# A change to a kernel

A Trainium2 kernel in raw Bass. Each change is traced through the code before it is run; then its result is given, and at the end why.

## The inputs

From the reference program:

~~~python
D_MODEL = 1024
BATCH = 1
SEQ = 256
DEPTH = 2
CHUNK = 64
N_MEM = 256
NORM_EPS = 1e-6
NEG_BIG = -1e30
GATE_CLIP = 60.0
MIX_WIDTH = D_MODEL
POOL_WIDTH = MIX_WIDTH // 2
POOL_WINDOWS = (2, 4, 8, 16)
POOL_GROUPS = len(POOL_WINDOWS)
POOL_GROUP_DIM = POOL_WIDTH // POOL_GROUPS
REC_WIDTH = MIX_WIDTH - POOL_WIDTH
REC_EXPAND = 128
REC_HEADS = REC_WIDTH // REC_EXPAND
REC_HEAD_DIM = REC_WIDTH // REC_HEADS
ATT_HEADS = 16
ATT_HEAD_DIM = MIX_WIDTH // ATT_HEADS
BAND_CHUNKS = 8
BAND = (BAND_CHUNKS + 1) * CHUNK
REL_CLIP = 256
MEM_HEADS = 4
MEM_HEAD_DIM = D_MODEL // MEM_HEADS
FF_DIM = 4 * D_MODEL
N_EVEN = (DEPTH + 1) // 2
N_ODD = DEPTH // 2
N_A_LAYERS = DEPTH // 2
N_B_LAYERS = DEPTH - N_A_LAYERS
HEAD_DIM = 64
SB_HEADS = D_MODEL // HEAD_DIM
SWA_Q_HEADS = D_MODEL // HEAD_DIM
SWA_KV_HEADS = 4
SWA_GROUP = SWA_Q_HEADS // SWA_KV_HEADS
WINDOW = 128
Q_BLOCK = 128
D_FF = 2816
ROPE_THETA = 10000.0
RMS_EPS = 1e-6
FFN_RES_SCALE = 0.5
def setup_inputs(seed=0):
    out = dict(first_inputs(seed))
    for name, value in second_inputs(seed + 1).items():
        if name != "x":
            out[name + "_2"] = value
    return out
def setup_inputs(seed=0):
    import zlib
    import numpy as np
    out = dict(_drawn_inputs(seed))
    spreads = {}
    factors = {'rec_out_gain': 2.774,
     'rel_bias': 4.163,
     'ffn1_norm_2': 8.0,
     'mix_norm_2': 8.0,
     'ffn2_norm_2': 8.0,
     'kv_norm_2': 8.0,
     'swa_sinks_2': 200.0,
     'final_norm_2': 23.749}
    for name, (base, spread) in spreads.items():
        noise = np.random.default_rng([zlib.crc32(name.encode()), seed]).standard_normal(out[name].shape)
        drawn = base * np.exp(spread * noise) if base else spread * noise
        out[name] = __import__('jax').numpy.asarray(drawn.astype(out[name].dtype))
    for name, factor in factors.items():
        out[name] = (out[name] * factor).astype(out[name].dtype)
    return out
~~~

## The kernel

This version passes the check below. Parts that the changes do not touch are left out, as marked.

~~~python
from contextlib import ExitStack
import numpy as np
import concourse.bass as bass
from concourse import mybir
P = 128
S = 256
TB = S // P
D = 1024
KT = D // P
CH = 256
RAW = 3
RING = 3
AHEAD = RING - 1
EPS = 1e-6
# ... lines 15 to 17 left out
FF = 4096
DFF = 2816
LEVELS = (64, 32, 16, 8, 4, 2, 1)
# ... lines 21 to 29 stand in the diff
CONTEXTS_BEHIND = {6: (0,), 7: (1,), 9: (2,), 10: (3,), 11: (4,), 12: (5,), 13: (6, 7)}
class Counts:
    def __init__(self, norm, rms, xn, turned, x, y, chunk, copied, hid, hid_hi, up, head, ctx, rot, front, summed, added):
        self.norm, self.rms, self.xn, self.turned, self.x, self.y = norm, rms, xn, turned, x, y
        self.chunk, self.copied, self.added = chunk, copied, added
        self.hid, self.hid_hi, self.up, self.head, self.ctx, self.rot, self.front, self.summed = hid, hid_hi, up, head, ctx, rot, front, summed
def constants():
# ... lines 37 to 42 left out
    for m in LEVELS:
        half = (i // m) % 2
# ... lines 45 to 49 left out
        same = (i[:, None] // (2 * m)) == (i[None, :] // (2 * m))
# ... lines 51 to 71 left out
    half = 32
# ... lines 73 to 86 left out
def build(nc, a, out):
# ... lines 88 to 97 left out
    def sem(name):
        return ctx.enter_context(nc.semaphore(name))
    with ctx:
        raw = sb("raw", [P, RAW, 2048])
        w_hi = sb("w_hi", [P, RING, 2048], f32r)
        w_lo = sb("w_lo", [P, RING, 2048], f32r)
        x = sb("x", [P, TB, D])
        xn = sb("xn", [P, TB, D])
# ... lines 106 to 110 left out
        gain = sb("gain", [P, 2, D])
        ident = sb("ident", [P, P])
        zeros = sb("zeros", [P, 512], bf16)
        stat = sb("stat", [P, 8, 2 * N_NORMS])
        eps = sb("eps", [P, 3])
# ... lines 116 to 118 left out
        Y = ctx.enter_context(nc.psum_tensor("Y", [P, 4, 512], f32))
        C = ctx.enter_context(nc.psum_tensor("C", [P, 4, 512], f32))
        used = [0]
        def room(cols, start=None):
# ... lines 123 to 133 left out
        scores = room(3 * 4 * P)
# ... lines 135 to 146 left out
        pool_c = [both[0].rearrange(flat), fall[0]]
        pooled = both[1]
        mem_x = tiles(arena[:, 4 * TB * 512:4 * TB * 512 + TB * D], TB)
# ... lines 150 to 156 stand in the diff
        SEEN = 3 * P
        SINKED = SEEN + 2
        front = room(2 * SEEN + 4 * S)
        pr_all = room(3 * 2 * SINKED)
        pT_all = room(3 * 2 * S)
        bias = [front[:, 2 * SEEN + i * 2 * S:2 * SEEN + (i + 1) * 2 * S] for i in range(2)]
# ... lines 163 to 190 left out
        chunk_done = sem("chunk_done")
# ... lines 192 to 196 left out
        squared = sem("squared")
        guessed = sem("guessed")
        x_ready = sem("x_ready")
        xn_ready = sem("xn_ready")
# ... lines 201 to 207 stand in the diff
        gate_summed, up_summed = sem("gate_summed"), sem("up_summed")
        front_ready, front_turned, front_hi = sem("front_ready"), sem("front_turned"), sem("front_hi")
        hid_hi = sem("hid_hi")
        hid_lo = sem("hid_lo")
        act_seq = sem("act_seq")
        dve_seq = sem("dve_seq")
        tokens_in = [sem(f"tokens_in{b}") for b in range(TB)]
        mem_in, ident_in = sem("mem_in"), sem("ident_in")
        setup = sem("setup")
        out_done = sem("out_done")
# ... lines 218 to 298 left out
        gain_rows = [ng[0, 0], a["mem_norm_gain"], *(ng[0, i] for i in range(1, 6)), *(ng[1, i] for i in range(6)),
                     a["ffn1_norm_2"][0], a["mix_norm_2"][0], a["ffn2_norm_2"][0], a["kv_norm_2"],
                     a["ffn1_norm_2"][1], a["mix_norm_2"][1], a["ffn2_norm_2"][1], a["final_norm_2"]]
        net = [("norm", "at"), ("even_cols", even_cols, even_to), ("even",), ("rows", "w_out_ab", 0),
# ... lines 303 to 321 left out
        N_REL, N_GLU = FF // CH, DFF // CH
# ... lines 323 to 349 left out
        before, so_far = [], dict(norm=0, rms=0, xn=0, turned=0, x=0, y=0, chunk=0, copied=0, hid=0,
# ... lines 351 to 360 left out
        for s, at in before:
# ... lines 362 to 411 left out
        def _(sp):
            def load(src, slot, at, first=False):
                if not first:
                    sp.wait_ge(lo_split, at - RAW + 1)
                sp.dma_start(raw[:, slot, :].rearrange("p (k n) -> p k n", k=src.shape[1]), src) \
                    .then_inc(loaded[slot], 16)
            def load_halves(src, n):
# ... lines 419 to 425 stand in the diff
                n = at.chunk
                if s[0] in ("mem_att", "even_cols", "kv_cols", "meanwhile"):
                    for i, spec in enumerate(s[1]):
# ... lines 429 to 432 left out
                        if s[0] == "even_cols" and i == RAW:
                            sp.dma_start(mem_x, a["mem"][0].rearrange("(b p) d -> p b d", p=P)).then_inc(mem_in, 16)
# ... lines 435 to 447 left out
                elif s[0] == "relu_ff":
                    l, end = s[1], n + 2 * N_REL - 1
                    load(col("w_ff1", l, 0), n % RAW, n)
                    with nc.sync.Fori(0, (N_REL - 1) // 3) as t:
                        for j in range(3):
                            up, down = n + 1 + 2 * j, n + 2 + 2 * j
# ... lines 454 to 456 left out
                elif s[0] == "swiglu":
                    wi, wo, l, end = s[1] + "_w_in_2", s[1] + "_w_out_2", s[2], n + 3 * N_GLU - 1
                    load(col(wi, l, 0), n % RAW, n)
                    load(col(wi, l, N_GLU), (n + 1) % RAW, n + 1)
                    with nc.sync.Fori(0, (N_GLU - 1) // 2) as t:
                        for j in range(2):
                            gate = n + 2 + 3 * j
                            load(col(wi, l, j + 1, t * (2 * CH)), gate % RAW, t * 6 + gate)
                            load(col(wi, l, N_GLU + j + 1, t * (2 * CH)), (gate + 1) % RAW, t * 6 + (gate + 1))
# ... lines 466 to 483 stand in the diff
                for b, (first, end) in enumerate(blocks):
                    p = probs[k % 3][:, :, first:end]
                    share = a_stat[:, 2, 4 * k + b:4 * k + 4:2][:, :, None].broadcast_to([P, 2, end - first])
                    last = nc.gpsimd.tensor_tensor(p, p, share, ALU.mult)
                last.then_inc(probs_scaled, 2)
            for s, at in before:
                if s[0] == "even_cols":
                    pool.wait_ge(half_hi, HALVED)
                if s[0] in ("norm", "post", "even_cols", "meanwhile", "kv_cols") and s != ("norm", "same") and at.norm > 0:
                    for i in range(at.norm, at.norm + (2 if s[0] == "meanwhile" else 1)):
                        if i >= 2:
                            pool.wait_ge(*gain_done[i - 2])
                        pool.dma_start(gain[:, i % 2, :], gain_rows[i].partition_broadcast(P)).then_inc(gains_in[i % 2], 16)
                if s[0] == "even_cols":
                    pool.dma_start(lb, a["rec_lb_logits"][0].partition_broadcast(P)).then_inc(lb_in, 16)
                    pool.wait_ge(chunk_done, at.chunk + 2)
                    for i in range(2):
                        pool.dma_start(pool_c[i], a["pool"][:, i * 4 * S:(i + 1) * 4 * S]).then_inc(pool_in, 16)
                    pool.wait_ge(chunk_done, at.chunk + 4)
# ... lines 503 to 507 left out
                elif s[0] == "kv_cols":
                    pool.wait_ge(x_ready, at.x)
# ... lines 510 to 513 left out
                elif s[0] == "swa":
# ... lines 515 to 519 left out
                    pool.wait_ge(x_ready, at.x)
# ... lines 521 to 525 left out
                    def times_cos(c):
# ... lines 527 to 532 left out
                        nc.gpsimd.tensor_tensor(tiles(rot[0], 2), halves(qT, c), cos, ALU.mult).then_inc(by_cos, 1)
# ... lines 534 to 543 left out
                elif s[0] == "att" and s[1] == "band":
                    pool.wait_ge(x_ready, at.x)
                    for i in range(2):
                        nc.gpsimd.memset(tiles(bias[i], 2)[64:P, :, 192:S], NEG).then_inc(bias_masked, 1)
# ... lines 548 to 562 left out
                elif s[0] == "att":
                    pool.wait_ge(x_ready, at.x)
# ... lines 565 to 567 left out
                    nc.gpsimd.tensor_scalar(unseen_b[:], mask[:, 0:P], -1.0, -NEG, ALU.add, ALU.mult).then_inc(unseen_ready, 1)
                    nc.gpsimd.tensor_copy(ident_b[:], ident[:]).then_inc(unseen_ready, 1)
        @block.scalar
        def _(act):
            seq = [0]
            def again(ins):
                seq[0] += 1
                ins.then_inc(act_seq, 1)
                act.wait_ge(act_seq, seq[0])
            def exp_and_ln():
                nc.scalar.preload_act_table_set("natural_log_exp_and_others")
            def hi(n, t=None):
# ... lines 580 to 583 left out
                if n >= RING:
                    act.wait_ge(chunk_done, step(6, n - RING + 1))
                nc.scalar.activation(w_hi[:, n % RING, :], raw[:, n % RAW, :], ACT.Copy).then_inc(hi_split, 1)
            def hi_front(n):
                act.wait_ge(half_in[n], 16)
                nc.scalar.activation(w_hi[:, n, 0:1024], raw[:, n, 0:1024], ACT.Copy).then_inc(half_hi, 1)
            def hi_back(n):
                act.wait_ge(loaded[n], 16)
                nc.scalar.activation(w_hi[:, n, 1024:2048], raw[:, n, 1024:2048], ACT.Copy).then_inc(hi_split, 1)
            def guess(src, b, at, shift=0):
                j = 2 * at.rms + b
                nc.scalar.activation(xn[:, b, :], src, ACT.Square, accum_out=stat[:, 0, j:j + 1]).then_inc(squared, 1)
                act.wait_ge(squared, j + 1 + shift)
                ln = nc.scalar.activation(stat[:, 1, j:j + 1], stat[:, 0, j:j + 1], ACT.Ln, bias=eps[:, 1:2], scale=4.0 / D)
# ... lines 598 to 605 stand in the diff
                        act.wait_ge(mem_in, 16)
                    elif at.x == 0:
                        act.wait_ge(tokens_in[b], 16)
                    else:
                        act.wait_ge(x_ready, at.x - 1 + b)
                    guess(mem_x[:, b, :] if to == "mem" else x[:, b, :], b, at)
            def norm_hi(to, at, banks, blocks=range(TB)):
                for b in blocks:
                    for h in range(2):
                        act.wait_ge(xt_ready, at.turned + 2 * b + h + 1)
                        nc.scalar.activation((mem_h if to == "mem" else at_h)[:, 4 * h:4 * h + 4, b * P:(b + 1) * P],
                                             tiles(banks[:, 2 * b + h, :], 4), ACT.Copy).then_inc(at_hi, 1)
            def x_guess(b, at, shift=0):
                act.wait_ge(x_ready, at.x - 1 + b)
                guess(x[:, b, :], b, at, shift)
            def y_guess(b, at, shift=0):
                if b == 0:
                    act.wait_ge(y_ready, at.y)
                else:
# ... lines 625 to 631 stand in the diff
                norm_hi("at", then, C, [1])
            def post_ahead(at, then, banks, late):
                y_guess(0, at)
# ... lines 635 to 638 left out
                x_guess(0, then, -1)
# ... lines 640 to 658 left out
            def post(at, behind_rows):
# ... lines 660 to 663 left out
            def copied(i, specs, to, at):
                if specs[i][3] == "W":
                    if to[i] is not None:
                        first = (i - 1) % 4
                        act.wait_ge(chunk_done, at.chunk + i + 1)
                        nc.scalar.activation(to[i], C[:, first:first + 2, :], ACT.Copy).then_inc(cols_copied, 2)
                    return
                act.wait_ge(chunk_done, at.chunk + i + 1)
                if specs is not even_cols:
                    nc.scalar.activation(to[i], two_banks(i)[:, :, 0:S], ACT.Copy).then_inc(half_copied, 1)
# ... lines 674 to 677 left out
            def part_copied(i, kind, at):
                if i == 0:
                    return
                if i == 1:
                    act.wait_ge(chunk_done, at.chunk + 2)
                    for b in range(TB):
                        nc.scalar.activation(vt[:, b, 0:512], value_banks(kind)[b], ACT.Copy).then_inc(cols_copied, 1)
# ... lines 685 to 762 left out
            def swiglu(at):
                n = at.chunk
                def gate(j, t=None):
                    step = (lambda k, v: v) if t is None else (lambda k, v: t * k + v)
                    act.wait_ge(gate_summed, step(2, at.up + j))
                    nc.scalar.activation(relu[j % 2], total[0], ACT.Silu).then_inc(cols_copied, 1)
                hi(n + AHEAD)
                act.wait_ge(chunk_done, n + 1)
                nc.scalar.activation(relu[0], Y[:, 0, :], ACT.Silu).then_inc(cols_copied, 1)
                hi(n + 1 + AHEAD)
                def three(j, t=None):
                    b = n + 2 + 3 * j + AHEAD
                    hi(b, t)
                    gate(j + 1, t)
                    if j == 0:
                        front_out(at).then_inc(front_hi, 1)
                    hi(b + 1, t)
                    hi(b + 2, t)
                three(0)
                with nc.scalar.Fori(0, GLU_TURNS) as t:
                    for j in range(1, 3):
                        three(j, t)
                for j in range(1 + 2 * GLU_TURNS, N_GLU - 1):
                    three(j)
# ... lines 787 to 797 left out
            def mem_att(specs, to, at):
                n, h0 = at.chunk, at.head
                def mem_exps(i):
# ... lines 801 to 803 left out
                    for b in range(TB):
                        j = 2 * i + b
                        last = nc.scalar.activation(pr[i % 3][:, b * S:(b + 1) * S], mem_bank(i)[:, b * S:(b + 1) * S], ACT.Exp,
                                                    bias=a_stat[:, 0, j:j + 1], scale=0.0625, accum_out=a_stat[:, 1, j:j + 1])
# ... lines 808 to 833 left out
            def exps(kind, p, at):
# ... lines 835 to 840 left out
                for h in (2 * p, 2 * p + 1):
                    act.wait_ge(scores_scaled, h0 + h + 1)
                    for b, (first, end) in enumerate(SEEN_BLOCKS if kind == "band" else ((0, P + 1), (P + 1, SINKED))):
                        j = 2 * h + b
                        last = nc.scalar.activation(probs[p % 3][:, h % 2, first:end], seen[h % 4][:, first:end], ACT.Exp, scale=-1.0,
                                                    bias=a_stat[:, 0, j:j + 1], accum_out=a_stat[:, 1, j:j + 1])
# ... lines 847 to 924 left out
            def even_cols_(specs, to, at):
                f = f_t.rearrange(flat)
                for i in range(len(specs)):
# ... lines 928 to 953 left out
                    elif i == 8:
# ... lines 955 to 961 left out
                        for g in range(4):
                            last = nc.scalar.activation(hid_pairs[0][:, g, :], Y[:, 2 + g // 2, g % 2 * S:(g % 2 + 1) * S], ACT.Copy,
                                                        scale=pscale[:, g:g + 1])
# ... lines 965 to 1026 left out
        def _(dve):
            V = nc.vector
            seq = [0]
            def again(ins):
                seq[0] += 1
                ins.then_inc(dve_seq, 1)
                dve.wait_ge(dve_seq, seq[0])
            def lo(n, t=None):
# ... lines 1035 to 1037 left out
                V.tensor_tensor(w_lo[:, n % RING, :], raw[:, n % RAW, :], w_hi[:, n % RING, :].bitcast(f32),
                                ALU.subtract).then_inc(lo_split, 1)
            def lo_part(n, i):
                dve.wait_ge(hi_split, n + 1)
                cols = slice(i * 1024, (i + 1) * 1024)
                return V.tensor_tensor(w_lo[:, n % RING, cols], raw[:, n % RAW, cols], w_hi[:, n % RING, cols].bitcast(f32), ALU.subtract)
            def lo_front(n):
                dve.wait_ge(half_hi, n + 1)
                V.tensor_tensor(w_lo[:, n, 0:1024], raw[:, n, 0:1024], w_hi[:, n, 0:1024].bitcast(f32),
                                ALU.subtract).then_inc(half_lo, 1)
            def lo_back(n):
                dve.wait_ge(hi_split, n + 1)
                V.tensor_tensor(w_lo[:, n, 1024:2048], raw[:, n, 1024:2048], w_hi[:, n, 1024:2048].bitcast(f32),
                                ALU.subtract).then_inc(lo_split, 1)
            def newton(guess, mean, scratch):
                again(V.tensor_tensor(scratch[0], guess, guess, ALU.mult))
                again(V.tensor_tensor(scratch[0], scratch[0], mean, ALU.mult))
                again(V.tensor_scalar(scratch[1], scratch[0], -0.5, 1.5, ALU.mult, ALU.add))
                again(V.tensor_tensor(scratch[2], guess, scratch[1], ALU.mult))
            def rms(b, at, shift):
                j = 2 * at.rms + b
                guess, v4, part, r = (stat[:, k, j:j + 1] for k in (2, 3, 4, 6))
# ... lines 1060 to 1065 stand in the diff
                    dve.wait_ge(first_gain_ready, 1)
                    by = Y[:, 0:2, :].rearrange(flat)
                else:
                    dve.wait_ge(gains_in[at.norm % 2], 16 * ((at.norm + 1) // 2))
                    by = gain[:, at.norm % 2, :]
                return V.scalar_tensor_tensor(xn[:, b, cols], src[:, cols], stat[:, 6, j:j + 1], by[:, cols], ALU.mult, ALU.mult)
            def norm_scale(to, at, blocks=range(TB), shift=0, parts=1):
                for b in blocks:
# ... lines 1074 to 1076 left out
                    for i in range(parts):
                        cols = slice(i * D // parts, (i + 1) * D // parts)
                        scaled(src, b, at, to == "same", cols).then_inc(xn_ready, 2 // parts)
            def norm_lo(to, at, banks, blocks=range(TB), some=range(2)):
                h, l = (mem_h, mem_l) if to == "mem" else (at_h, at_l)
                for b in blocks:
                    for k in some:
                        dve.wait_ge(at_hi, at.turned + 2 * b + k + 1)
                        part = (slice(None), slice(4 * k, 4 * k + 4), slice(b * P, (b + 1) * P))
# ... lines 1086 to 1094 stand in the diff
                    norm_lo(to, at, C, [0], [1])
                    lo_back(0)
                    norm_lo(to, at, C, [1])
# ... lines 1098 to 1105 left out
            def post_add(b):
                V.tensor_tensor(x[:, b, :], x[:, b, :], xn[:, b, :], ALU.add).then_inc(x_ready, 1)
            def post(at, behind_lo=False):
# ... lines 1109 to 1113 left out
            def post_ahead(at, then, banks, late):
# ... lines 1115 to 1126 left out
                    lo_part(then.chunk - 1 + AHEAD, 1).then_inc(lo_split, 1)
                norm_lo("at", then, banks, [1])
                if late:
# ... lines 1130 to 1135 stand in the diff
                if doubled:
                    lo_part(then.chunk - 1 + AHEAD, 0)
                    norm_scale("at", then, [1], 0, 2)
                    norm_lo("at", then, C, [1])
                    lo_part(then.chunk - 1 + AHEAD, 1).then_inc(lo_split, 1)
                    return
                lo_part(then.chunk - 1 + AHEAD, 0)
# ... lines 1143 to 1148 stand in the diff
                for i in range(n):
                    if n == 2 and i == 1:
                        added(1, to, at)
# ... lines 1152 to 1159 left out
            def add(factor, at, blocks=range(TB)):
                for b in blocks:
                    if b == 0:
                        dve.wait_ge(y_ready, at.y)
                    else:
                        dve.wait_ge(chunk_done, at.chunk)
                    V.scalar_tensor_tensor(x[:, b, :], Y[:, 2 * b:2 * b + 2, :].rearrange(flat), factor, x[:, b, :],
                                           ALU.mult, ALU.add).then_inc(x_ready, 1)
            def cols(first, n, at):
                for i in range(first, n):
                    lo(at.chunk + i + AHEAD)
            def added(i, to, at):
                dve.wait_ge(half_copied, at.added + i + 1)
                V.tensor_tensor(to[i], two_banks(i)[:, :, S:2 * S], to[i], ALU.add).then_inc(cols_added, 1)
            def part_added(i, k, kind, at):
                dve.wait_ge(half_copied, at.added + 2 * (i - 2) + k + 1)
                to, parts, size = qkv_half(i, k, kind)
                V.scalar_tensor_tensor(to, parts[1], size, to, ALU.mult, ALU.add).then_inc(cols_added, 1)
            def front_out(at, turned_hi, count):
                dve.wait_ge(turned_hi, count)
                V.tensor_tensor(hid_l[:, 0, :], Y[:, 2, :], hid_h[:, 0, :].bitcast(f32), ALU.subtract).then_inc(hid_lo, 1)
            def relu_ff(at):
                n = at.chunk
                def units(j, t=None):
                    dve.wait_ge(chunk_done, n + 2 * j if t is None else t * 6 + (n + 2 * j))
                    V.reduce_sum(tiles(total[j % 3], 2), halves_of(j % 2), X).then_inc(up_summed, 1)
                    dve.wait_ge(hid_hi, at.hid_hi + j + 1 if t is None else t * 3 + (at.hid_hi + j + 1))
                    V.tensor_tensor(hid_l[:, j % 3, :], full[j % 3], hid_h[:, j % 3, :].bitcast(f32),
                                    ALU.subtract).then_inc(hid_lo, 1)
                def last_sum(k):
# ... lines 1190 to 1192 left out
                    else:
                        dve.wait_ge(chunk_done, n + 2 * j)
                    V.reduce_sum(total[j % 3][:, k * S:(k + 1) * S], half_of_pair(j % 2, k), X).then_inc(up_summed, 1)
                def last_lo(k):
                    j, part = N_REL - 1, slice(k * S, (k + 1) * S)
                    dve.wait_ge(hid_hi, at.hid_hi + j + k + 1)
                    V.tensor_tensor(hid_l[:, j % 3, part], full[j % 3][:, part], hid_h[:, j % 3, part].bitcast(f32),
                                    ALU.subtract).then_inc(hid_lo, 1)
# ... lines 1201 to 1220 left out
            def swiglu(at):
                n = at.chunk
                def units(j, t=None):
                    step = (lambda k, v: v) if t is None else (lambda k, v: t * k + v)
                    dve.wait_ge(chunk_done, step(6, n + 3 * j + 1))
                    V.reduce_sum(tiles(total[1], 2), halves_of(1), X).then_inc(up_summed, 1)
                    dve.wait_ge(cols_copied, step(2, at.copied + j + 1))
                    dve.wait_ge(up_summed, step(2, at.summed + j))
                    up = total[1]
                    V.tensor_tensor(full[j % 2], up, relu[j % 2], ALU.mult)
                    V.tensor_tensor(hid_h[:, j % 2, :], up, relu[j % 2], ALU.mult).then_inc(up_used, 1)
                    dve.wait_ge(up_used, step(2, at.up + j))
                    V.tensor_tensor(hid_l[:, j % 2, :], full[j % 2], hid_h[:, j % 2, :].bitcast(f32),
                                    ALU.subtract).then_inc(hid_lo, 1)
                lo(n + AHEAD)
                lo(n + 1 + AHEAD)
                dve.wait_ge(chunk_done, n + 2)
                dve.wait_ge(cols_copied, at.copied + 1)
                V.tensor_tensor(full[0], Y[:, 1, :], relu[0], ALU.mult).then_inc(front_ready, 1)
                def gate(j, t=None):
                    step = (lambda k, v: v) if t is None else (lambda k, v: t * k + v)
                    dve.wait_ge(chunk_done, step(6, n + 3 * j))
                    if j >= 2:
                        dve.wait_ge(cols_copied, step(2, at.copied + j))
                    V.reduce_sum(tiles(total[0], 2), halves_of(0), X).then_inc(gate_summed, 1)
                def three(j, t=None):
                    b = n + 2 + 3 * j + AHEAD
                    lo(b, t)
                    gate(j + 1, t)
                    if j == 0:
                        front_out(at, front_hi, at.up // (N_GLU - 1) + 1)
                    lo(b + 1, t)
                    units(j + 1, t)
                    lo(b + 2, t)
                three(0)
                with nc.vector.Fori(0, GLU_TURNS) as t:
                    for j in range(1, 3):
                        three(j, t)
                for j in range(1 + 2 * GLU_TURNS, N_GLU - 1):
                    three(j)
# ... lines 1261 to 1504 left out
            def even(at):
                dve.wait_ge(chunk_done, at.chunk)
                V.tensor_copy(v_t, C[:, 0:2, :]).then_inc(v_copied, 1)
                dve.wait_ge(decays_hi, 1)
                V.tensor_tensor(f_l, tiles(f_t.rearrange(flat), 4), f_h.bitcast(f32), ALU.subtract).then_inc(decays_lo, 1)
                for l in range(2 + len(LEVELS)):
                    if l < 1 + len(LEVELS):
# ... lines 1512 to 1518 left out
                        V.tensor_tensor(by_half(both[l % 2], 1), by_half(q_d, 1), by_half(decay, 1), ALU.mult).then_inc(level_both, 1)
# ... lines 1520 to 1542 left out
                again(V.tensor_scalar(h_stat[:, 3, :], h_stat[:, 0, :], 1.0 / P, EPS, ALU.mult, ALU.add))
                newton(h_stat[:, 2, :], h_stat[:, 3, :], [h_stat[:, k, :] for k in range(4, 7)])
                for b in range(TB):
                    r = h_stat[:, 6, 4 * b:4 * b + 4][:, :, None].broadcast_to([P, 4, P])
                    again(V.tensor_tensor(tiles(xn[:, b, 0:512], 4), tiles(C[:, 2 + b, :], 4), r, ALU.mult))
                    V.tensor_tensor(xn[:, b, 0:512], xn[:, b, 0:512], g_t[:, b, :], ALU.mult).then_inc(rec_normed, 1)
                for b in range(TB):
                    dve.wait_ge(rec_hi, b + 1)
                    part = (slice(None), slice(4, 8), slice(b * P, (b + 1) * P))
# ... lines 1552 to 1557 stand in the diff
                elif s == ("norm", "ahead"):
                    (last, last_at) = before[i - 1]
                    if last[0] == "post":
# ... lines 1561 to 1568 stand in the diff
                    post(at)
                elif s[0] == "add":
                    add(s[1], at)
# ... lines 1572 to 1592 left out
        def _(pe):
            mm = nc.tensor.matmul
            def split_ready(n, t=None):
                pe.wait_ge(lo_split, n + 1 if t is None else t * 6 + (n + 1))
            def front_part(n, h, l, b, to, split, passes=(0, 2, 1)):
                wh, wl = (w[:, n % RING, :].rearrange("p (k c) -> p k c", k=KT) for w in (w_hi, w_lo))
                part = slice(b * P, (b + 1) * P)
                for j in passes:
# ... lines 1601 to 1604 left out
                    for k in range(KT):
                        if j != 1 and k % 4 == 0:
                            pe.wait_ge(at_hi if j == 0 else at_lo, split + 2 * b + k // 4 + 1)
                        still, moving = ((h, wh), (h, wl), (l, wh))[j]
# ... lines 1609 to 1620 left out
            def pair_chunk(n, hl, pair, t=None, some=range(2)):
                wh, wl = (w[:, n % RING, :].rearrange("p (k c) -> p k c", k=KT) for w in (w_hi, w_lo))
# ... lines 1623 to 1648 left out
            def col_chunk(n, kind, h, l, bank, t=None, split=None, some=range(2)):
# ... lines 1650 to 1652 left out
                wh, wl = (w[:, n % RING, :].rearrange("p (k c) -> p k c", k=KT) for w in (w_hi, w_lo))
# ... lines 1654 to 1671 left out
            def two_chunk(n, hl, banks, turned=None, some=range(2)):
# ... lines 1673 to 1675 left out
                wh, wl = (w[:, n % RING, :].rearrange("p (k c) -> p k c", k=KT) for w in (w_hi, w_lo))
# ... lines 1677 to 1684 left out
            def two_block(n, hl, banks, b, split, some=range(2)):
                wh = w_hi[:, n % RING, :].rearrange("p (k c) -> p k c", k=KT)
# ... lines 1687 to 1694 left out
            def two_lo(n, hl, banks, some=range(2)):
                wl = w_lo[:, n % RING, :].rearrange("p (k c) -> p k c", k=KT)
# ... lines 1697 to 1702 left out
            def wide_chunk(n, h, l, banks, part):
                split_ready(n)
                wh, wl = (w[:, n % RING, :].rearrange("p (k c) -> p k c", k=4) for w in (w_hi, w_lo))
# ... lines 1706 to 1712 left out
            def wide_front(n, at, banks, turn):
                split = at.turned - 4
                def part(i, b, j):
                    wh, wl = (w[:, (n + i) % RING, :].rearrange("p (k c) -> p k c", k=4) for w in (w_hi, w_lo))
# ... lines 1717 to 1721 left out
                    for k in range(4):
                        tokens = (slice(None), 4 * i + k, slice(b * P, (b + 1) * P))
                        still, moving = ((at_h, wh), (at_h, wl), (at_l, wh))[j]
# ... lines 1725 to 1736 left out
            def col_halves(n, bank, at=None):
                wh, wl = (w[:, n, :].rearrange("p (k c) -> p k c", k=KT) for w in (w_hi, w_lo))
                for i in range(2):
                    part = slice(i * P, (i + 1) * P)
                    for step, (half, j) in enumerate(((0, 0), (1, 0), (0, 2), (0, 1), (1, 2), (1, 1))):
# ... lines 1742 to 1747 left out
                        for k in range(4 * half, 4 * half + 4):
                            still, moving = ((at_h, wh), (at_h, wl), (at_l, wh))[j]
# ... lines 1750 to 1752 left out
            def row_chunk(n, h, l, first, end, t=None, blocks=range(TB), parts=range(2)):
                split_ready(n, t)
                wh, wl = (w[:, n % RING, :].rearrange("p (k c) -> p k c", k=2) for w in (w_hi, w_lo))
# ... lines 1756 to 1766 left out
            def cols(specs, at, some=None):
# ... lines 1768 to 1837 left out
            def stay_warm(n):
                for _ in range(n):
                    mm(C[:, 3, :], zeros[:, 0:P], zeros[:], start=True, stop=True)
            def hidden(slot):
                return [[t[:, slot, k * S:(k + 1) * S] for k in range(2)] for t in (hid_h, hid_l)]
            def relu_ff(at, same):
# ... lines 1844 to 1846 left out
                def down(j, t=None, blocks=range(TB), parts=range(2)):
                    end = j == N_REL - 1
                    if end:
                        pe.wait_ge(hid_lo, at.hid + j + 1 + max(parts))
                    else:
                        pe.wait_ge(hid_lo, at.hid + j + 1 if t is None else t * 3 + (at.hid + j + 1))
                    row_chunk(n + 2 * N_REL - 1 if end else n + 2 * j + 2, *hidden(j % 3), t is None and j == 0, end, t, blocks, parts)
                split = at.turned - 4
                if same:
# ... lines 1856 to 1858 left out
                    last.then_inc(chunk_done, 1)
# ... lines 1860 to 1862 left out
                else:
# ... lines 1864 to 1866 left out
                    front_part(n, at_h, at_l, 1, front_bank, split, range(3)).then_inc(chunk_done, 1)
                    pair_block(n + 1, at_hl, 1, 1)
                    front_turn(at)
                    pair_lo(n + 1, at_hl, 1).then_inc(chunk_done, 1)
# ... lines 1871 to 1875 left out
                for j in range(1 + 3 * REL_TURNS, N_REL - 1):
                    if j < N_REL - 2:
                        up(j + 1)
                        down(j)
# ... lines 1880 to 1882 left out
                        last.then_inc(up_halved, 1)
                down(N_REL - 2, None, [0])
                down(N_REL - 1, None, [0], [0])
# ... lines 1886 to 1892 stand in the diff
                def gate_up(j, t=None):
                    if j >= 2:
                        pe.wait_ge(gate_summed, at.up + j - 1 if t is None else t * 2 + (at.up + j - 1))
                    pair_chunk(n + 3 * j - 1, hl, 0, t)
                    if j >= 2:
                        pe.wait_ge(up_summed, at.summed + j - 1 if t is None else t * 2 + (at.summed + j - 1))
                    pair_chunk(n + 3 * j, hl, 1, t)
                def down(j, t=None, blocks=range(TB), parts=range(2)):
                    pe.wait_ge(hid_lo, at.hid + j + 1 if t is None else t * 2 + (at.hid + j + 1))
                    end = j == N_GLU - 1
                    row_chunk(n + 3 * N_GLU - 1 if end else n + 3 * j + 4, *hidden(j % 2), t is None and j == 0, end, t, blocks, parts)
                split = at.turned - 4
                if same:
                    pe.wait_ge(cols_copied, at.copied)
                front_part(n, h, l, 0, Y[:, 0, :], split, range(3))
                if same:
                    rope_keys(at)
                front_part(n + 1, h, l, 0, Y[:, 1, :], split, (0, 2))
                if not same:
                    turn_block(1, at.xn, C)
                front_part(n + 1, h, l, 0, Y[:, 1, :], split, (1,))
                front_part(n, h, l, 1, Y[:, 0, :], split).then_inc(chunk_done, 1)
                front_part(n + 1, h, l, 1, Y[:, 1, :], split).then_inc(chunk_done, 1)
                pair_chunk(n + 2, hl, 0)
                front_turn(at)
                pair_chunk(n + 3, hl, 1)
                if at.rot > 0:
                    pe.wait_ge(rotated, at.rot)
                down(0)
                with nc.tensor.Fori(0, GLU_TURNS) as t:
                    for j in range(1, 3):
                        gate_up(j + 1, t)
                        down(j, t)
                for j in range(1 + 2 * GLU_TURNS, N_GLU - 1):
                    gate_up(j + 1)
                    if j < N_GLU - 2:
                        down(j)
                down(N_GLU - 2, None, [0])
# ... lines 1931 to 1937 stand in the diff
                h0 = at.head
                def mem_scores(i):
                    pe.wait_ge(cols_added, at.added + i + 1)
                    if i >= 2:
                        pe.wait_ge(probs_ready, h0 + i - 1)
                    for b in range(TB):
                        for k in range(2):
                            last = mm(mem_bank(i)[:, b * S:(b + 1) * S], qT[:, 2 * i + k, b * P:(b + 1) * P],
# ... lines 1946 to 1981 left out
            def scores(kind, p, at, bank):
# ... lines 1983 to 2213 left out
            def even(at):
# ... lines 2215 to 2277 left out
                def rec_turn(b):
                    pe.wait_ge(rec_normed, b + 1)
                    for h in range(4):
                        last = nc.tensor.transpose(C[:, b, h * P:(h + 1) * P], xn[:, b, h * P:(h + 1) * P], ident[:])
# ... lines 2282 to 2285 left out
                out_part(at, 1, [1])
                rec_turn(1)
                for b in range(TB):
# ... lines 2289 to 2302 stand in the diff
                    elif last[0] == "post":
                        stay_warm(WARM_MEM if after[0] == "relu_ff" else WARM_AHEAD)
                    blockwise = after[0] in ("relu_ff", "swiglu", "kv_cols", "att", "even_cols", "swa")
# ... lines 2306 to 2311 left out
                elif s[0] == "rows":
                    if s[1] != "w_out_ab":
                        rows(at, after[0] == "post")
                elif s[0] == "even_cols":
                    even_cols_(s[1], at)
# ... lines 2317 to 2323 stand in the diff
                    kv_cols_(at)
                elif s[0] == "att":
                    att(s[1], s[2], at)
# ... lines 2327 to 2344 left out
~~~

## The check

Each version is built for the chip and then run in the instruction-level simulator with its race detector on. The run must end, and the outputs must be finite and agree with the reference within bounds. A version can fail by a data race, a semaphore race, a deadlock, NaN or inf, wrong values, a read of memory that it has not written, or a refusal by the build. The simulator fills memory that was never written with NaN and refuses most reads of bytes that still belong to an earlier tile. The race detector takes semaphore waits and drains, with what follows from them, as order. Queue order serves between TensorE's matmuls and transposes, except in the row-tile case below; on another engine it does not order a compute instruction's write after an earlier compute instruction's read, whatever the distance. It also counts as data races, when nothing orders them, two engines on one PSUM bank and 32-partition quadrant, reads included; two matmuls from different row tiles of one tiling mode into one bank and quadrant; and two Pool instructions in which different Q7 cores both read or both write the same 16 partitions, the cores being counted from each operand's start partition. A wait on an engine's compute instruction covers its earlier compute instructions. Most reads of SBUF or PSUM bytes last written under another tensor's name are refused, padding included.

## Change 1, to the kernel above

~~~diff
--- before.py
+++ after.py
@@ -21,9 +21,10 @@
 POOL_WINDOWS = (2, 4, 8, 16)
 GATE_CLIP = 60.0
 N_NORMS = 24
-WARM_START, WARM_MEM, WARM_AHEAD, WARM_BLOCK = 4, 10, 11, 3
+WARM_FIRST, WARM_START, WARM_MEM, WARM_AHEAD, WARM_BLOCK = 3, 4, 10, 11, 3
 PAIRS = 8
 HALVED = 2
+BY_ACT = 640
 PARTS = ("v0", "v1", "q0", "k0", "q1", "k1", "q2", "k2", "q3", "k3", "v2", "v3")
 SCORES_BEHIND = {4: 0, 5: 1, 6: 2, 7: 3, 8: 4, 9: 5, 10: 6, 11: 7}
 TURNS_BEHIND = {5: 0, 6: 1, 7: 2, 8: 3, 9: 4, 10: 5, 11: 6, 12: 7}
@@ -150,7 +151,7 @@
         exp_f = k_d.rearrange(flat)
         soft_f = fall[1]
         key = scores[:, 0:TB * 512]
-        first_row, first_ones = scores[0:1, 0:D], scores[0:1, D:D + P]
+        first_rows, first_ones = scores[:, 0:D], scores[:, D:D + P]
         room(0, 0)
         qT, kT = (tiles(room(8 * S), 8) for _ in range(2))
         vt = tiles(room(TB * D), TB)
@@ -201,7 +202,10 @@
         xt_ready = sem("xt_ready")
         at_hi = sem("at_hi")
         at_lo = sem("at_lo")
+        zeros_set, first_rows_cleared = sem("zeros_set"), sem("first_rows_cleared")
         first_gain_in, first_ones_set, first_gain_ready = sem("first_gain_in"), sem("first_ones_set"), sem("first_gain_ready")
+        rest_squared = sem("rest_squared")
+        half_summed, x_half, last_r, last_scaled = sem("half_summed"), sem("x_half"), sem("last_r"), sem("last_scaled")
         half_in = [sem(f"half_in{i}") for i in range(HALVED)]
         half_hi, half_lo = sem("half_hi"), sem("half_lo")
         gains_in = [sem(f"gains_in{i}") for i in range(2)]
@@ -419,7 +423,7 @@
                 to = raw[:, n, :].rearrange("p (k n) -> p k n", k=KT)
                 sp.dma_start(to[:, 0:4, :], src[:, 0:4, :]).then_inc(half_in[n], 16)
                 sp.dma_start(to[:, 4:8, :], src[:, 4:8, :]).then_inc(loaded[n], 16)
-            sp.dma_start(first_row, gain_rows[0][None, :]).then_inc(first_gain_in, 16)
+            sp.dma_start(first_rows[P - 1:P, :], gain_rows[0][None, :]).then_inc(first_gain_in, 16)
             for b in range(TB):
                 sp.dma_start(x[:, b, :], a["x"][0, b * P:(b + 1) * P, :]).then_inc(tokens_in[b], 16)
             for s, at in before:
@@ -466,18 +470,17 @@
                             load(row(wo, l, j, t * (2 * CH)), (gate + 2) % RAW, t * 6 + (gate + 2))
                     load(row(wo, l, N_GLU - 1), end % RAW, end)
                 elif s == ("norm", "out"):
-                    for b in range(TB):
-                        for i in range(2):
-                            sp.wait_ge(xn_ready, 2 * (at.xn + b) + i + 1)
+                    for b, i, scaled_parts in ((0, 0, 1), (0, 1, 2), (1, 1, 3)):
+                            sp.wait_ge(xn_ready, 2 * at.xn + scaled_parts)
                             part = slice(i * 512, (i + 1) * 512)
                             sp.dma_start(out[0, b * P:(b + 1) * P, part], xn[:, b, part]).then_inc(out_done, 16)
             sp.wait_ge(out_done, 16 * 2 * TB)
         @block.gpsimd
         def _(pool):
+            nc.gpsimd.memset(first_ones, 1.0).then_inc(first_ones_set, 1)
             for i, factor in enumerate((1, 4, -4)):
-                nc.gpsimd.memset(eps[:, i:i + 1], factor * EPS)
-            nc.gpsimd.memset(zeros[:], 0.0).then_inc(setup, 1)
-            nc.gpsimd.memset(first_ones, 1.0).then_inc(first_ones_set, 1)
+                last = nc.gpsimd.memset(eps[:, i:i + 1], factor * EPS)
+            last.then_inc(setup, 1)
             pool.dma_start(ident[:], a["ident"]).then_inc(ident_in, 16)
             def scale(k, share_no, probs, blocks):
                 pool.wait_ge(shares_ready, share_no)
@@ -598,8 +601,42 @@
                 nc.scalar.activation(stat[:, 3, j:j + 1], stat[:, 0, j:j + 1], ACT.Identity, bias=eps[:, 2:3], scale=-4.0 / D)
                 again(ln)
                 nc.scalar.activation(stat[:, 2, j:j + 1], stat[:, 1, j:j + 1], ACT.Exp, scale=-0.5).then_inc(guessed, 1)
+            shared = [0]
+            def shared_guess(b, at):
+                j = 2 * at.rms + b
+                shared[0] += 1
+                if at.x == 0:
+                    act.wait_ge(tokens_in[b], 16)
+                else:
+                    act.wait_ge(x_ready, at.x - 1 + b)
+                nc.scalar.activation(xn[:, b, 0:BY_ACT], x[:, b, 0:BY_ACT], ACT.Square, accum_out=stat[:, 0, j:j + 1]).then_inc(squared, 1)
+                act.wait_ge(squared, j + 1)
+                act.wait_ge(rest_squared, shared[0])
+                again(nc.scalar.activation(stat[:, 1, j:j + 1], stat[:, 0, j:j + 1], ACT.Ln, bias=stat[:, 5, j:j + 1], scale=4.0 / D))
+                nc.scalar.activation(stat[:, 2, j:j + 1], stat[:, 1, j:j + 1], ACT.Exp, scale=-0.5).then_inc(guessed, 1)
+            def last_guess(at):
+                j, low, high = 2 * at.rms + 1, slice(0, 512), slice(512, D)
+                act.wait_ge(x_half, 1)
+                nc.scalar.activation(xn[:, 1, low], x[:, 1, low], ACT.Square, accum_out=stat[:, 0, j:j + 1]).then_inc(squared, 1)
+                act.wait_ge(squared, j + 1)
+                again(nc.scalar.activation(stat[:, 5, j:j + 1], stat[:, 0, j:j + 1], ACT.Identity, bias=eps[:, 1:2], scale=4.0 / D))
+                act.wait_ge(x_ready, at.x)
+                nc.scalar.activation(xn[:, 1, high], x[:, 1, high], ACT.Square, accum_out=stat[:, 7, j:j + 1]).then_inc(squared, 1)
+                act.wait_ge(squared, j + 2)
+                again(nc.scalar.activation(stat[:, 1, j:j + 1], stat[:, 7, j:j + 1], ACT.Ln, bias=stat[:, 5, j:j + 1], scale=4.0 / D))
+                nc.scalar.activation(stat[:, 2, j:j + 1], stat[:, 1, j:j + 1], ACT.Exp, scale=-0.5).then_inc(guessed, 1)
+                act.wait_ge(last_r, 2)
+                nc.scalar.activation(xn[:, 1, low], xn[:, 1, low], ACT.Copy, scale=stat[:, 6, j:j + 1]).then_inc(last_scaled, 1)
+                act.wait_ge(last_scaled, 1)
+                act.dma_start(out[0, P:2 * P, low], xn[:, 1, low]).then_inc(out_done, 16)
             def norm_guess(to, at, behind_rows=False):
                 for b in range(TB):
+                    if at.x == 0 and to == "at" and b == 0:
+                        shared_guess(0, at)
+                        continue
+                    if to == "out" and b == 1:
+                        last_guess(at)
+                        continue
                     if behind_rows and b == 1:
                         hi(at.chunk - 1 + AHEAD)
                     if to == "mem":
@@ -625,7 +662,7 @@
                     act.wait_ge(chunk_done, at.chunk)
                 guess(Y[:, 2 * b:2 * b + 2, :], b, at, shift)
             def add_ahead(then):
-                x_guess(0, then)
+                shared_guess(0, then)
                 hi(then.chunk - 1 + AHEAD)
                 norm_hi("at", then, C, [0])
                 x_guess(1, then)
@@ -1060,6 +1097,23 @@
                 dve.wait_ge(guessed, j + 1 + shift)
                 again(V.scalar_tensor_tensor(part, guess, v4, guess, ALU.mult, ALU.mult))
                 again(V.scalar_tensor_tensor(r, part, 3.0, guess, ALU.add, ALU.mult))
+            shared = [0]
+            def shared_square(b, at):
+                shared[0] += 1
+                j, rest = 2 * at.rms + b, x[:, b, BY_ACT:D]
+                if at.x == 0:
+                    dve.wait_ge(tokens_in[b], 16)
+                else:
+                    dve.wait_ge(x_ready, at.x - 1 + b)
+                again(V.tensor_tensor_reduce(out=xn[:, b, BY_ACT:D], in0=rest, in1=rest, scale=1.0, scalar=0.0,
+                                             op0=ALU.mult, op1=ALU.add, accum_out=stat[:, 7, j:j + 1]))
+                V.tensor_scalar(stat[:, 5, j:j + 1], stat[:, 7, j:j + 1], 4.0 / D, 4 * EPS, ALU.mult, ALU.add).then_inc(rest_squared, 1)
+            def shared_mean(b, at):
+                j = 2 * at.rms + b
+                dve.wait_ge(squared, j + 1)
+                dve.wait_ge(rest_squared, shared[0])
+                again(V.scalar_tensor_tensor(stat[:, 3, j:j + 1], stat[:, 0, j:j + 1], -4.0 / D, stat[:, 5, j:j + 1],
+                                             ALU.mult, ALU.subtract))
             def scaled(src, b, at, same=False, cols=slice(0, D)):
                 j = 2 * at.rms + b - 2 * same
                 if at.norm == 0:
@@ -1086,9 +1140,10 @@
                         V.tensor_tensor(l[part], tiles(banks[:, 2 * b + k, :], 4), h[part].bitcast(f32),
                                         ALU.subtract).then_inc(at_lo, 1)
             def norm(to, at):
+                if at.chunk == 0:
+                    shared_square(0, at)
+                    shared_mean(0, at)
                 norm_scale(to, at, parts=2)
-                if to == "out":
-                    return
                 if at.chunk == 0:
                     norm_lo(to, at, C, [0], [0])
                     lo_front(0)
@@ -1130,6 +1185,8 @@
                     lo(then.chunk - 1 + AHEAD)
             def add_ahead(factor, at, then, doubled):
                 add(factor, at, [0])
+                shared_square(0, then)
+                shared_mean(0, then)
                 norm_scale("at", then, [0], 0, 2)
                 add(factor, at, [1])
                 norm_lo("at", then, C, [0])
@@ -1143,6 +1200,28 @@
                 norm_scale("at", then, [1], 0, 2)
                 lo_part(then.chunk - 1 + AHEAD, 1).then_inc(lo_split, 1)
                 norm_lo("at", then, C, [1])
+            def add_last(factor, at, then):
+                j, low, high = 2 * then.rms + 1, slice(0, 512), slice(512, D)
+                guess, v4, part, r = (stat[:, k, j:j + 1] for k in (2, 3, 4, 6))
+                by = gain[:, then.norm % 2, :]
+                add(factor, at, [0])
+                dve.wait_ge(half_summed, 1)
+                V.scalar_tensor_tensor(x[:, 1, low], Y[:, 2, :], factor, x[:, 1, low], ALU.mult, ALU.add).then_inc(x_half, 1)
+                rms(0, then, 0)
+                scaled(x[:, 0, :], 0, then, cols=low).then_inc(xn_ready, 1)
+                dve.wait_ge(chunk_done, at.chunk)
+                V.scalar_tensor_tensor(x[:, 1, high], Y[:, 3, :], factor, x[:, 1, high], ALU.mult, ALU.add).then_inc(x_ready, 1)
+                scaled(x[:, 0, :], 0, then, cols=high).then_inc(xn_ready, 1)
+                dve.wait_ge(x_half, 1)
+                dve.wait_ge(squared, j + 1)
+                V.tensor_tensor(xn[:, 1, low], x[:, 1, low], by[:, low], ALU.mult).then_inc(last_r, 1)
+                dve.wait_ge(squared, j + 2)
+                again(V.scalar_tensor_tensor(v4, stat[:, 7, j:j + 1], -4.0 / D, stat[:, 5, j:j + 1], ALU.mult, ALU.subtract))
+                dve.wait_ge(guessed, j + 1)
+                again(V.scalar_tensor_tensor(part, guess, v4, guess, ALU.mult, ALU.mult))
+                V.scalar_tensor_tensor(r, part, 3.0, guess, ALU.add, ALU.mult).then_inc(last_r, 1)
+                dve.wait_ge(last_r, 2)
+                scaled(x[:, 1, :], 1, then, cols=high).then_inc(xn_ready, 1)
             def meanwhile(specs, to, at):
                 then, n = behind_post(at), len(specs)
                 post(at, True)
@@ -1552,6 +1631,8 @@
                     V.tensor_tensor(at_l[part], tiles(C[:, b, :], 4), at_h[part].bitcast(f32), ALU.subtract).then_inc(rec_lo, 1)
                     if b == 0:
                         lo(at.chunk + 1 + AHEAD)
+            V.memset(zeros[:], 0.0).then_inc(zeros_set, 1)
+            V.memset(first_rows[0:P - 1, :], 0.0).then_inc(first_rows_cleared, 1)
             for i, (s, at) in enumerate(before):
                 if s == ("norm", "same"):
                     rope_keys(at)
@@ -1561,8 +1642,10 @@
                         post_ahead(last_at, at, Y if net[i + 1][0] == "relu_ff" else C, net[i - 2][0] == "rows")
                     else:
                         add_ahead(last[1], last_at, at, net[i + 1][0] == "swa")
-                elif s[0] in ("post", "add") and net[i + 1] == ("norm", "ahead"):
+                elif s[0] in ("post", "add") and net[i + 1][0] == "norm":
                     continue
+                elif s == ("norm", "out"):
+                    add_last(before[i - 1][0][1], before[i - 1][1], at)
                 elif s[0] == "norm":
                     norm(s[1], at)
                 elif s[0] == "post":
@@ -1886,7 +1969,15 @@
                 down(N_REL - 1, None, [0], [1])
                 down(N_REL - 2, None, [1])
                 down(N_REL - 1, None, [1])
-            def swiglu(at, same):
+            def last_rows(n, h, l):
+                wh, wl = (w[:, n % RING, :].rearrange("p (k c) -> p k c", k=2) for w in (w_hi, w_lo))
+                for half, done in ((0, half_summed), (1, chunk_done)):
+                    for k in range(2):
+                        for still, moving, j in ((h[k], wh, 0), (h[k], wl, 1), (l[k], wh, 2)):
+                            last = mm(Y[:, 2 + half, :], still[:, P:2 * P], moving[:, k, half * 512:(half + 1) * 512],
+                                      start=False, stop=k == 1 and j == 2)
+                    last.then_inc(done, 1)
+            def swiglu(at, same, final):
                 n = at.chunk
                 h, l = (mem_h, mem_l) if same else (at_h, at_l)
                 hl = mem_hl if same else at_hl
@@ -1931,7 +2022,10 @@
                 down(N_GLU - 2, None, [1], [0])
                 down(N_GLU - 1, None, [0])
                 down(N_GLU - 2, None, [1], [1])
-                down(N_GLU - 1, None, [1])
+                if final:
+                    last_rows(n + 3 * N_GLU - 1, *hidden((N_GLU - 1) % 2))
+                else:
+                    down(N_GLU - 1, None, [1])
             def half_of(t, h):
                 return t[64 * (h % 2):64 * (h % 2) + 64, h // 2, :]
             def mem_att(specs, at):
@@ -2289,14 +2383,16 @@
                     pe.wait_ge(rec_lo, b + 1)
                     for r in (2, 3):
                         out_part(at, r, [b])
-            pe.wait_ge(setup, 1)
+            pe.wait_ge(zeros_set, 1)
             for (s, at), last, after in zip(before, [None] + net, net[1:] + [None]):
                 if s[0] == "norm" and s[1] not in ("out", "same"):
                     if last is None:
+                        stay_warm(WARM_FIRST)
                         pe.wait_ge(first_ones_set, 1)
+                        pe.wait_ge(first_rows_cleared, 1)
                         pe.wait_ge(first_gain_in, 16)
                         for k in range(2):
-                            gained = mm(Y[:, k, :], first_ones, first_row[:, k * 512:(k + 1) * 512], start=True, stop=True)
+                            gained = mm(Y[:, k, :], first_ones, first_rows[:, k * 512:(k + 1) * 512], start=True, stop=True)
                         gained.then_inc(first_gain_ready, 1)
                         stay_warm(WARM_START)
                         pe.wait_ge(ident_in, 16)
@@ -2317,7 +2413,7 @@
                 elif s[0] == "relu_ff":
                     relu_ff(at, last[0] == "meanwhile")
                 elif s[0] == "swiglu":
-                    swiglu(at, last == ("norm", "same"))
+                    swiglu(at, last == ("norm", "same"), s == before[-3][0])
                 elif s[0] == "swa":
                     swa(at)
                 elif s[0] == "kv_cols":
~~~

### Trace

1. The hunks, in order.
- Constants: `WARM_FIRST` = 3 and `BY_ACT` = 640 are added.
- `first_row` and `first_ones` grow from one partition to 128: `scores[:, 0:1024]` and `scores[:, 1024:1152]`.
- Semaphores: `zeros_set`, `first_rows_cleared`, `rest_squared`, `half_summed`, `x_half`, `last_r` and `last_scaled`.
- SP: the first gain goes to partition 127, and the output stores become three.
- Pool: `first_ones` comes first, `setup` moves to the last `eps` memset, and the `zeros` memset leaves.
- ScalarE: `shared_guess`, `last_guess`, and changed `norm_guess` and `add_ahead`.
- VectorE: `shared_square`, `shared_mean`, `add_last`, two startup memsets, and changed dispatch.
- TensorE: `last_rows` on Y banks 2 and 3, a `final` flag, and changed startup waits.

2. Startup gain broadcast. Partitions 0..126 of `first_rows` are zeroed by VectorE (`first_rows_cleared`), and partition 127 comes from the DMA (`first_gain_in`, 16). `first_ones` is all 128 partitions of 1.0 (`first_ones_set`). TensorE waits for all three before the matmul. The product per output row is 127 zeros plus gain, so the value is unchanged. The writers touch disjoint bytes: rows 0..126, row 127, and columns 1024..1151. `scores` has 3*4*128 = 1536 columns, so 1152 fit. Could an early writer of `scores` now hit the wider operand? Its bytes include the old row 0 if it writes full tiles, and that row already had to be ordered behind this same matmul. The memset reaches such a writer through the matmul too. This closes on the printed lines.

3. `zeros` is written by VectorE and read only by `stay_warm` in the printed lines, which TensorE reaches after `pe.wait_ge(zeros_set, 1)`. The three warm matmuls write C bank 3 and the gain matmuls write Y. `setup` now sits on the last `eps` memset, and a wait on it covers the other two. The ScalarE wait on `setup` is left out; its target of 1 still means all of `eps`.

4. Shared square, first norm. ScalarE squares columns 0..639 into `xn` and sums into stat row 0. VectorE squares 640..1023 and sums into row 7. Each waits `tokens_in[0]`. `again` orders the row 7 write before the `tensor_scalar` that makes row 5 = 4/D*rest + 4*EPS. ScalarE waits `rest_squared` 1 and forms Ln(4/D*s0 + row 5), which is ln(4v). `shared_mean` gives -4/D*s0 - row 5 = -4v. With g = 1/(2*sqrt(v)), part = -1 and r = (3-1)*g = 1/sqrt(v). The signs are right. All operands are SBUF starting at partition 0, so no quadrant mismatch arises.

5. Counts of `rest_squared`. ScalarE counts one at the first norm (`at.x == 0 and to == "at" and b == 0`) and one per `add_ahead`. VectorE counts one when `at.chunk == 0` and one per `add_ahead`. The sequences agree. `squared` still rises by one per block up to the last norm's block 0, so `j + 1` holds for block 0.

6. `add_ahead` for a middle layer. `add` for block 0 raises `x_ready` to `then.x - 1`; both engines wait for that. VectorE now writes `xn[:, 0, 640:]`. Is TensorE still transposing the old `xn`? VectorE waited `y_ready` for the finished feed-forward product, which TensorE issued after those transposes. The old ScalarE square of this region is behind the earlier `guessed` wait. Then `norm_scale` overwrites the ScalarE columns after `guessed`, which follows its square. ScalarE needs `rest_squared` before `hi`, while VectorE supplies it before needing any new ScalarE result. No cycle appears.

7. Dispatch. `net[i + 1][0] == "norm"` now skips every add or post before any norm. Index `i + 1` exists if the list ends in `("norm", "out")`. The full `net` is left out. "same" shares the square statistics of the norm before it and `kv_norm_2` directly precedes `ffn1_norm_2[1]`, which fits `kv_cols` lying between; no printed line shows an add before another plain norm. `before[-3][0]` is the last swiglu tuple if the tail is swiglu, add, norm out; the name and the layer number in it keep it distinct.

8. `last_rows`. N_GLU = 11, so the end chunk is n+32 and the slot is 10 % 2 = 0, the same as `down(10)` uses. `down(N_GLU - 1, None, [0])` has already waited the `hid_lo` target and the weight split. The stationary columns P:2P are block 1. Bank 2 takes six matmuls over k = 0,1, then bank 3 takes six, with `start=False` onto the sums already there. The Trainium skill's PSUM page says a matmul without the first flag adds where the bit is set, so the sum continues. `half_summed` becomes 1 after bank 2, and `chunk_done` gets its one increment after bank 3. The matmuls complete in program order. VectorE reads bank 2 while TensorE writes bank 3: distinct banks, no collision.

9. `add_last` against `last_guess`. Block 0: `x_ready` at.x-1, ordinary guess, `guessed` j, then `rms(0)` and two scaled halves.
- Low half of block 1: `x_half` 1, ScalarE square, `squared` j+1, row 5 = 4/D*s + 4*EPS, held by `again`.
- High half: `x_ready` at.x, square into row 7, `squared` j+2, then Ln and `guessed` j+1.
- VectorE waits `squared` j+2 before reading rows 5 and 7; that covers the earlier ScalarE write of row 5. The result is again -4v.
Nothing waits backward: ScalarE's first need of `last_r` comes after it has issued the `guessed` increment VectorE needs.

10. `xn` at the end. VectorE writes low*gain after `squared` j+1, with its own `x` write held by `x_half`. `last_r` reaches 2 only when this write and r are done. ScalarE scales in place and waits `last_scaled` before its DMA. VectorE waits `last_r` 2, which covers its own r and the earlier `x` high write, then scales the high half over the ScalarE square covered by `squared` j+2. The unguarded-looking `gain` read comes after `scaled` on block 0 waited `gains_in`.

11. Output counts. `xn_ready` rises by three single steps; SP waits 2*at.xn+1, +2, +3 for (0,low), (0,high), (1,high). ScalarE stores (1,low). Four DMAs add 64 = 16*2*TB, and the only wait is for the full total. Every quarter is written once, and `out_done` has no intermediate wait that a mixed order could satisfy.

12. Own-engine hazards again. The x high write follows the low write on disjoint bytes. `scaled` for block 0 reads x written before `rms`, whose `again` waits cover it. Stat columns are unique to each norm, but for "same", which reads those of the norm before it. Seven added semaphores and no added tensors raise no visible space question.

13. No fault is established. The riskiest new access is VectorE's `xn[:, 0, BY_ACT:D]` scratch write, closed by `add`'s `dve.wait_ge(y_ready, at.y)`; next is the split bank 2 read, closed by `half_summed`. The remaining doubt is the left-out `net` and the builder's treatment of `tensor_tensor_reduce`. The forecast is a pass.

Verdict before the run: it passes the check (chance of passing: 80 in 100).

### Result

The version passed the check. It also gave the right result on a Trainium2 chip.

## Why change 1 passed

A near version failed with a data race:

~~~text
RaceCondition: Single-core race (core 0)
READ(stat) without proper synchronization with prior op WRITE(stat) which is DVE instruction #666, but this READ is only synchronized with DVE instructions through #665.
Prior Instruction I-4070 : DVE TensorScalarPtr wait:S[dve_seq]>=92 out=[dt.float32@stat_set+268:[[384, 128], [1, 1]]] in=[dt.float32@stat_set+364:[[384, 128], [1, 1]], 0.00390625, 0.000004] op0=AluOpType.mult reverse0=False op1=AluOpType.add reverse1=False apply_transpose=False is_tensor_scalar_addr=False is_scalar_tensor_tensor=False is_tensor_tensor_scan=False negate_second_output=False  update:S[rest_squared]++1
[cut]
~~~

From that version to this one:

~~~diff
--- before.py
+++ after.py
@@ -1098,5 +1098,7 @@
                 again(V.scalar_tensor_tensor(part, guess, v4, guess, ALU.mult, ALU.mult))
                 again(V.scalar_tensor_tensor(r, part, 3.0, guess, ALU.add, ALU.mult))
+            shared = [0]
             def shared_square(b, at):
+                shared[0] += 1
                 j, rest = 2 * at.rms + b, x[:, b, BY_ACT:D]
                 if at.x == 0:
@@ -1110,5 +1112,5 @@
                 j = 2 * at.rms + b
                 dve.wait_ge(squared, j + 1)
-                dve.wait_ge(rest_squared, 1)
+                dve.wait_ge(rest_squared, shared[0])
                 again(V.scalar_tensor_tensor(stat[:, 3, j:j + 1], stat[:, 0, j:j + 1], -4.0 / D, stat[:, 5, j:j + 1],
                                              ALU.mult, ALU.subtract))
~~~

Several instructions pass [P, 1] statistics to one another on VectorE. In `shared_square` the last one writes `stat[:, 5, j:j + 1]` with `.then_inc(rest_squared, 1)` and no `again`. `shared_mean` then reads that column on the same engine.

The near version waited with `dve.wait_ge(rest_squared, 1)`. That protects only the first use, because afterwards the semaphore already stands at 1.

The message fits. With 48 columns per row of `stat`, offset 268 is row 5, column 28, and 364 is row 7, column 28. The prior write is therefore a later norm's `tensor_scalar`, I-4070, DVE #666. The reader was covered only through #665, likely the reduce held by `again`. The message does not name the reader. It is likely `shared_mean`, the only place where the wait differs.

This version counts uses and waits `dve.wait_ge(rest_squared, shared[0])`. The target rises with each increment, so each read is held behind its own write. ScalarE has a counter of its own, raised at the same norms.

The deciding rule is the check's: waits and drains give order. The Trainium skill's VectorE page agrees that a same-engine read after write needs a semaphore, and reports stale [P, 1] statistics on trn2. Whether the near version reads stale on the chip was not run.

The trace in hindsight. The forecast was right. Step 5 came closest: it counted the `rest_squared` increments and uses per norm. It never quoted VectorE's own `dve.wait_ge(rest_squared, shared[0])`, and step 4 described the row 5 write and the `shared_mean` value without closing that same-engine read. Step 13 named the `xn` scratch write as the riskiest access, while the near version failed on `stat`.

Step 7 rested on the left-out `net`, and step 2 on unseen early writers of `scores`. The pass settles both for this version, and also step 13's doubt about `tensor_tensor_reduce`. Recounted: 16 * 2 * 2 = 64, six matmuls per bank, seven new semaphores.

To carry over. When a helper that is used several times gains a semaphore between two instructions of VectorE, check that the wait target grows with each use. Check the reader on the producing engine as well as the one on the other engine.
